# A change to a kernel

A Trainium2 kernel in raw Bass. Each change is traced through the code before it is run; then its result is given, and at the end why.

## The inputs

From the reference program:

~~~python
D_MODEL = 1024
BATCH = 1
SEQ = 256
DEPTH = 2
HEAD_DIM = 64
SCALE = HEAD_DIM ** -0.5
ROPE_THETA = 10000.0
NORM_EPS = 1e-5
BAND = 128
A_HEADS = 8
A_KV_HEADS = 2
A_GROUP = A_HEADS // A_KV_HEADS
CMP_BLOCK = 32
CMP_STRIDE = 16
CMP_HIDDEN = 256
SEL_BLOCK = 64
SEL_TOPK = 16
NSA_WINDOW = 512
NSA_QBLOCK = 64
N_BRANCH = 3
B_HEADS = 8
B_KV_HEADS = 2
B_GROUP = B_HEADS // B_KV_HEADS
B_WINDOW = 128
C_HEADS = 16
C_PATTERNS = ((128, 1), (512, 4), (2048, 16))
A_Q = A_HEADS * HEAD_DIM
A_KV = A_KV_HEADS * HEAD_DIM
A_GATES = A_HEADS * N_BRANCH
B_Q = B_HEADS * HEAD_DIM
B_KV = B_KV_HEADS * HEAD_DIM
EVEN_IN = A_Q + 6 * A_KV + A_GATES + B_Q + 2 * B_KV
EVEN_MIX = A_Q + B_Q
ODD_IN = 3 * C_HEADS * HEAD_DIM
ODD_MIX = C_HEADS * HEAD_DIM
FFN_HIDDEN = -(-8 * D_MODEL // (3 * 256)) * 256
N_EVEN = (DEPTH + 1) // 2
N_ODD = DEPTH // 2
D_HEAD = 64
GRID_W = 64
Q_BLOCK = 128
RMS_EPS = 1e-6
H_A = D_MODEL // (2 * D_HEAD)
WIN_R = 8
WIN_C = 16
H_B = D_MODEL // (2 * D_HEAD)
def setup_inputs(seed=0):
    out = dict(first_inputs(seed))
    for name, value in second_inputs(seed + 1).items():
        if name != "x":
            out[name + "_2"] = value
    return out
def setup_inputs(seed=0):
    import zlib
    import numpy as np
    out = dict(_drawn_inputs(seed))
    spreads = {}
    factors = {'attn_norm': 4.511,
     'final_norm': 2.747,
     'cmp_pe_k': 8.0,
     'cmp_pe_v': 7.512,
     'sinks': 6.771,
     'gq_a_2': 6.423,
     'gk_a_2': 6.609,
     'rpb_a_2': 3.394,
     'gq_b_2': 8.0,
     'gk_b_2': 8.0,
     'g_cq_2': 8.0,
     'g_ckv_2': 5.942,
     'gq_c_2': 8.0,
     'gk_c_2': 8.0,
     'gq_d_2': 13.576,
     'lam_q1_2': 36.768,
     'lam_k1_2': 64.0,
     'lam_q2_2': 2.699,
     'lam_k2_2': 37.957,
     'gk_d_2': 4.001,
     'g_sub_d_2': 8.0}
    for name, (base, spread) in spreads.items():
        noise = np.random.default_rng([zlib.crc32(name.encode()), seed]).standard_normal(out[name].shape)
        drawn = base * np.exp(spread * noise) if base else spread * noise
        out[name] = __import__('jax').numpy.asarray(drawn.astype(out[name].dtype))
    for name, factor in factors.items():
        out[name] = (out[name] * factor).astype(out[name].dtype)
    return out
~~~

## The kernel

This version passes the check below. Parts that the changes do not touch are left out, as marked.

~~~python
import numpy as np
import concourse.bass as bass
from concourse import mybir
from contextlib import ExitStack
F32 = mybir.dt.float32
F32R = mybir.dt.float32r
BF16 = mybir.dt.bfloat16
ALU = mybir.AluOpType
ACT = mybir.ActivationFunctionType
AX = mybir.AxisListType
P = 128
T = 256
NT = T // P
D = 1024
KT = D // P
HD = 64
# ... lines 17 to 21 left out
MLA_D = 96
# ... lines 23 to 45 left out
    def projection(name, which=None):
# ... lines 47 to 91 left out
BANK = {d: 2 * (d % 2) for d in range(_d)}
# ... lines 93 to 129 left out
DVE_0 = [("KS",), ("D", 3), ("lo", 2, 1), ("lo", 2, 2), ("BT", 1), ("lo", 2, 3), ("D", 4), ("BT", 0), ("X", 0, 0),
# ... lines 131 to 135 left out
         ("SC", 5, 0), ("X", 6, 0), ("X", 6, 1), ("RQ", 0), ("SC", 5, 1), ("RK",), ("SC", 6, 0), ("X", 7, 0),
         ("X", 7, 1), ("ML", 0), ("D", 8), ("SC", 6, 1), ("ML", 1), ("SC", 7, 0), ("X", 8, 0), ("X", 8, 1),
         ("RQ", 1), ("SC", 7, 1), ("X", 9, 0), ("SC", 8, 0), ("X", 9, 1), ("SC", 8, 1), ("lo", 5, 1), ("X", 10, 0),
         ("X", 10, 1), ("SC", 9, 0), ("ML", 2), ("SC", 9, 1), ("ML", 3), ("X", 11, 0), ("X", 11, 1), ("SC", 10, 0),
         ("ML", 4), ("SC", 10, 1), ("SC", 11, 0), ("SC", 11, 1), ("ML", 5), ("lo", 5, 2), ("ML", 6), ("lo", 5, 3),
# ... lines 141 to 171 left out
DVE_1 = [("lo", 2, 0), ("lo", 2, 1), ("take", 0), ("lo", 2, 2), ("ROT", 0), ("take", 1), ("ROT", 1), ("lo", 2, 3),
         ("lo", 3, 0), ("lo", 3, 1), ("X", 0, 0), ("lo", 3, 2), ("X", 0, 1), ("take", 2), ("D", 5), ("D", 1),
         ("lo", 3, 3), ("X", 1, 0), ("SC", 0, 0), ("lo", 4, 0), ("lo", 4, 1), ("SC", 0, 1), ("X", 1, 1),
         ("lo", 4, 2), ("SC", 1, 0), ("SC", 1, 1), ("lo", 4, 3), ("take", 3), ("X", 2, 0), ("X", 2, 1), ("ROT", 3),
         ("X", 3, 0), ("X", 3, 1), ("SC", 2, 0), ("lo", 5, 0), ("SC", 2, 1), ("SC", 3, 0), ("lo", 5, 1),
         ("SC", 3, 1), ("take", 4), ("ROT", 4), ("ML", 0), ("lo", 5, 2), ("lo", 5, 3), ("X", 4, 0), ("X", 4, 1),
         ("D", 3), ("ML", 1), ("ML", 2), ("SC", 4, 0), ("X", 5, 0), ("D", 7), ("X", 5, 1), ("SC", 4, 1),
         ("lo", 6, 0), ("X", 6, 0), ("X", 6, 1), ("SC", 5, 0), ("SC", 5, 1), ("SC", 6, 0), ("take", 5), ("X", 7, 0),
         ("SC", 6, 1), ("X", 7, 1), ("ML", 3), ("lo", 6, 1), ("SC", 7, 0), ("SC", 7, 1), ("lo", 6, 2), ("ML", 4),
# ... lines 181 to 206 left out
DVE_2 = [("RD",), ("GT",), ("lo", 2, 0), ("take", 0), ("lo", 2, 1), ("RED", "qa"), ("lo", 2, 2), ("lo", 2, 3), ("take", 1),
         ("SCL", "qa"), ("lo", 3, 0), ("lo", 3, 1), ("lo", 3, 2), ("RED", "ka"), ("take", 2), ("SCL", "ka"),
         ("lo", 3, 3), ("lo", 4, 0), ("lo", 4, 1), ("lo", 5, 0), ("X", 0, 0), ("X", 0, 1), ("lo", 5, 1), ("take", 3),
         ("D", 1), ("X", 1, 0), ("X", 1, 1), ("RED", "qb"), ("SC", 0, 0), ("D", 3), ("SC", 0, 1), ("take", 4),
         ("lo", 5, 2), ("X", 2, 0), ("RED", "kb"), ("lo", 5, 3), ("SC", 1, 0), ("SC", 1, 1), ("SCL", "kb"),
         ("ROT", "kb", 0), ("X", 2, 1), ("SCL", "qb"), ("lo", 6, 0), ("lo", 6, 1), ("gt", 5), ("ROT", "qb", 0),
         ("ROT", "qb", 1), ("X", 3, 0), ("SC", 2, 0), ("X", 3, 1), ("SC", 2, 1), ("lo", 6, 2), ("X", 4, 0),
         ("lo", 6, 3), ("SC", 3, 0), ("X", 4, 1), ("SC", 3, 1), ("GM", 0), ("gt", 6), ("lo", 7, 0), ("SC", 4, 0),
         ("X", 5, 0), ("X", 5, 1), ("D", 5), ("SC", 4, 1), ("MP", 0), ("lo", 7, 1), ("SC", 5, 0), ("MP", 1),
         ("X", 6, 0), ("ML", 0), ("ML", 1), ("X", 6, 1), ("SC", 5, 1), ("lo", 7, 2), ("SC", 6, 0), ("MP", 2),
         ("MP", 3), ("X", 7, 0), ("X", 7, 1), ("ML", 2), ("SC", 6, 1), ("ML", 3), ("GM", 1), ("MP", 4), ("MP", 5), ("SC", 7, 0),
         ("SC", 7, 1), ("ML", 4), ("ML", 5), ("lo", 7, 3), ("MP", 6), ("MP", 7), ("ML", 6), ("ML", 7), ("lo", 8, 0),
# ... lines 219 to 237 left out
ACT_3 = [("take", 0), ("hi", 2, 0), ("LAMX",), ("hi", 2, 1), ("hi", 2, 2), ("hi", 2, 3), ("hi", 3, 0), ("hi", 3, 1),
         ("take", 1), ("SQ", "qd"), ("hi", 4, 0), ("LH", 0), ("hi", 5, 0), ("hi", 5, 1), ("hi", 5, 2), ("take", 2),
         ("SQ", "kd"), ("LH", 1), ("hi", 5, 3), ("take", 3), ("take", 4), ("SQ", "qc"), ("D", 0), ("hi", 6, 0),
         ("SQ", "kc"), ("hi", 6, 1), ("D", 2), ("E", 0, 0), ("E", 0, 1), ("hi", 6, 2), ("take", 5), ("C", 0, 1),
         ("hi", 6, 3), ("hi", 7, 0), ("E", 1, 0), ("E", 1, 1), ("E", 2, 0), ("hi", 7, 1), ("D", 6), ("OD", 0),
         ("E", 2, 1), ("D", 4), ("gt", 6, 0), ("hi", 7, 2), ("C", 1, 1), ("E", 3, 0), ("D", 8), ("E", 3, 1),
         ("hi", 7, 3), ("D", 10), ("hi", 8, 0), ("E", 4, 0), ("C", 2, 1), ("hi", 8, 1), ("E", 4, 1), ("hi", 8, 2),
         ("OD", 1), ("hi", 8, 3), ("OD", 2), ("C", 3, 1), ("E", 5, 0), ("E", 5, 1), ("C", 4, 0), ("hi", 9, 0),
         ("hi", 9, 1), ("C", 4, 1), ("OD", 3), ("E", 6, 0), ("gt", 7, 0), ("E", 6, 1), ("SILU",), ("C", 5, 0),
         ("C", 5, 1), ("E", 7, 0), ("E", 7, 1), ("C", 6, 0), ("C", 6, 1), ("OH", 0), ("C", 7, 0), ("MH", 4),
         ("OH", 1), ("C", 7, 1), ("MH", 5), ("MH", 6), ("hi", 9, 2), ("MH", 7), ("hi", 9, 3)]
DVE_3 = [("GT",), ("take", 0), ("LAMD",), ("lo", 2, 0), ("LS",), ("lo", 2, 1), ("lo", 2, 2), ("LSC",), ("lo", 2, 3),
         ("take", 1), ("LAMS",), ("lo", 3, 0), ("lo", 3, 1), ("RED", "qd"), ("LL", 0), ("lo", 4, 0), ("lo", 5, 0),
         ("SCL", "qd"), ("lo", 5, 1), ("take", 2), ("ROT", "qd"), ("RED", "kd"), ("lo", 5, 2), ("LL", 1),
# ... lines 252 to 259 stand in the diff
         ("X", 7, 1), ("ODG",), ("MP", 4), ("ON", 0), ("SC", 7, 0), ("ON", 1), ("SC", 7, 1), ("OL", 0), ("MP", 5), ("ML", 4),
         ("OL", 1), ("lo", 8, 1), ("lo", 8, 2), ("MP", 6), ("ML", 5), ("lo", 8, 3), ("lo", 9, 0), ("ML", 6),
         ("MP", 7), ("ML", 7), ("lo", 9, 1), ("lo", 9, 2), ("lo", 9, 3)]
POOL_3 = [("POW", "lora"), ("POW", "qd"), ("POW", "kd"), ("POW", "kc"), ("POW", "qc"), ("ODP",)]
number("norm6", range(4))
for _kind, *_at in PE_3:
    if _kind == "F":
        number("lora", _at)
# ... lines 268 to 277 left out
for _name, _n in [("ident", 128), ("gain0", KT), ("gain4", KT), ("gain5", KT), ("masks", 1152), ("cmask", 32), ("rope", 256), ("rope_q", 256), ("rope_ax", 256),
                  ("rope_mla", 128), ("rope_part", 64), ("fold", 64)]:
# ... lines 280 to 283 left out
for _name, _n in [("gq_a_2", 64), ("gk_a_2", 64), ("gq_b_2", 64), ("gk_b_2", 64), ("g_cq_2", 256), ("g_ckv_2", 128),
                  ("gq_c_2", 96), ("gk_c_2", 96), ("gq_d_2", 64), ("gk_d_2", 64), ("sinks", 8), ("lam_q1_2", 64),
# ... lines 286 to 289 left out
def net(nc, a, out):
    ctx = ExitStack()
    sems = {}
    def sem(name):
        if name not in sems:
            sems[name] = ctx.enter_context(nc.semaphore(name))
        return sems[name]
    BASE = 16896
    cursor = [BASE]
    def place(name, shape, dtype=F32, at=None):
        size = 2 if dtype == BF16 else 4
        for n in shape[1:]:
            size *= n
        where = cursor[0] if at is None else at
        t = nc.alloc_sbuf_tensor_at(name, shape, dtype, offset=where)
# ... lines 305 to 317 left out
    gtab = place("gtab", [P, NT, 4, HD])
# ... lines 319 to 323 left out
    small = place("small", [P, 736])
# ... lines 325 to 329 left out
    tmp = place("tmp", [P, 1536])
# ... lines 331 to 353 left out
    rope, rope_q, rope_ax = rt("rope", HD), rt("rope_q", HD), rt("rope_ax", HD)
    rope_mla, rope_part = rt("rope_mla", 32), rt("rope_part", 16)
    cmask = tab("cmask").rearrange("p (t c) -> p t c", t=NT)
    masks = tab("masks").rearrange("p (m c) -> p m c", m=3)
    gain = lambda n: gains[:, GAIN[n][0]:GAIN[n][0] + GAIN[n][1]]
    sinks = gain("sinks")
    zw = lambda w: z[:, 0:NT * w].rearrange("p (t n) -> p t n", t=NT)
    z0, z1, z2, z3 = zw(2072), zw(3072), zw(2304), zw(1952)
    gT = z[:, 4608:6656].rearrange("p (k t) -> p k t", k=KT)
    heads = lambda ap, w=HD: ap.rearrange("p t (h d) -> p t h d", d=w)
    kd = extra[:, 0:2560].rearrange("p (t h c d) -> p t h c d", t=NT, h=10, c=2)
# ... lines 365 to 372 left out
    lo_kv = extra[:, 1536:3584].rearrange("p (t n) -> p t n", t=NT)
    kcat = hA[:, :, 0:768].rearrange("p t (h d) -> p t h d", d=MLA_D)
    h1v = hA[:, 0, 512:1024].rearrange("p (f u h c) -> p f u h c", f=2, u=2, h=4)
    h1 = tmp[:, 1024:1280]
    sig = tmp[:, 1280:1408]
# ... lines 378 to 384 left out
    tm = lambda h, w=HD: tmp[:, 0:NT * h * w].rearrange("p (t h d) -> p t h d", t=NT, h=h)
# ... lines 386 to 388 left out
    tmp_kb = tmp[:, 1024:1280].rearrange("p (t h d) -> p t h d", t=NT, h=2)
    tmp_heads = lambda ap: tm(ap.shape[2], ap.shape[3])
    bc = lambda ap, shape: ap.to_broadcast(shape)
    ss, ms, rstd = small[:, 0:4], small[:, 4:6], small[:, 6:8]
    halfs = small[:, 8:72]
    hss, hrs = small[:, 72:136], small[:, 136:200]
    lora_ss, lora_rs = small[:, 248:252], small[:, 252:256]
    gates = small[:, 200:248].rearrange("p (t h b) -> p t h b", t=NT, h=8)
    esink = small[:, 280:296].rearrange("p (h t) -> p h t", t=NT)
    lam = small[:, 296:300]
    cm, cden, cfac = small[:, 300:316], small[:, 316:332], small[:, 332:348]
# ... lines 400 to 405 stand in the diff
    h1k = small[:, 604:664].rearrange("p (f n) -> p f n", f=2)
    kcT = small[:, 664:694]
    H1, KC, VC = OB + 1, 0, 64
    NORM_ORDER = {0: 0, 1: 1, 2: 2, 3: 3, 5: 4, 6: 5}
    NORM_EVENTS = {"ss": 4, "ms": 2, "rstd": 2, "h": 4}
    def norm_sem(what, k):
        return sem(f"norm4_{what}" if k == 4 else f"norm_{what}")
# ... lines 413 to 428 left out
    def unit_parts(n):
        name, c, k0, ks, w = UNITS[n]
        s = w_raw[:, n % RING, 0:ks * w].rearrange("p (k n) -> p k n", k=ks)
        rows = slice(k0 * P, (k0 + ks) * P)
        if name[:2] == "gu":
            src = a["w_gate_up"][int(name[2])][rows].rearrange("(k p) n -> p k n", p=P)
# ... lines 435 to 438 left out
        src = a[name][0][rows].rearrange("(k p) n -> p k n", p=P)
# ... lines 440 to 449 left out
    PREP = {
# ... lines 451 to 456 left out
        "prep3": [("qd", i) for i in range(4)] + [("kd", i) for i in range(4)]
        + [("qc", i) for i in range(8)] + [("kc", i) for i in range(8)],
    }
    BLOCK = {s: {key: n for n, key in enumerate(blocks)} for s, blocks in PREP.items()}
    def source(kind, i, t):
# ... lines 462 to 466 left out
        w, buf, lo = {"qp": (P, z0, 0), "qr": (P, hA, 0), "bq": (P, z0, 1304), "q": (P, z1, 0), "k": (P, z1, 1024),
                      "qa": (P, z2, 0), "ka": (P, z2, 512), "qb": (P, z2, 1536), "qd": (P, z3, 416),
                      "kd": (P, z3, 928), "qc": (MLA_D, lo_q, 0), "kc": (MLA_D, hA, 0)}[kind]
        return buf[:, t, lo + i * w:lo + (i + 1) * w]
    def pair_row(stage, kind, h):
        lo = HD * (h % 2)
        return reg[lo:lo + HD, BLOCK[stage][kind, h // 2], :]
    def dup_row(stage, kind, h, like):
        lo = HD * (like % 2)
        return reg[lo:lo + HD, BLOCK[stage][kind, h], :]
# ... lines 477 to 483 left out
    def instances(stage):
        out = []
        if stage == "attn0":
            for q, br, odd in ((q, br, odd) for q, br in BRANCHES_0 for odd in range(2)):
                    h = 2 * q + odd
                    kk, vlo = (("ks", 896), ("kw", 1152))[br]
                    out.append(dict(q=pair_row("prep0", "qr", h), k=dup_row("prep0", kk, h // 4, h),
                                    bias=mask_rows(0), v=(z0, vlo + HD * (h // 4), HD), causal=True, half=h % 2,
                                    pair=h // 2, first=br == 0, last=False, gate=(h, br + 1)))
            for h in range(8):
                out.append(dict(q=pair_row("prep0", "bq", h), k=dup_row("prep0", "bk", h // 4, h),
                                bias=mask_rows(1), v=(z0, 1944 + HD * (h // 4), HD), causal=True, half=h % 2,
                                pair=4 + h // 2, first=True, last=True, sink=h))
        if stage == "attn1":
            for h in range(16):
                out.append(dict(q=pair_row("prep1", "q", h), k=pair_row("prep1", "k", h), bias=mask_rows(2),
                                v=(z1, 2048 + HD * h, HD), causal=True, half=h % 2, pair=h // 2, first=True,
                                last=True))
        if stage == "attn2":
            for h in range(8):
                out.append(dict(q=pair_row("prep2", "qa", h), k=pair_row("prep2", "ka", h), bias=bias_rows(h),
                                v=(z2, 1024 + HD * h, HD), causal=False, half=h % 2, pair=h // 2, first=True,
                                last=True))
            for h in range(8):
                out.append(dict(q=pair_row("prep2", "qb", h), k=dup_row("prep2", "kb", h // 4, h), bias=None,
                                v=(z2, 2176 + HD * (h // 4), HD), causal=False, half=h % 2, pair=4 + h // 2,
                                first=True, last=True))
        if stage == "attn3":
            for h in range(8):
                out.append(dict(q=pair_row("prep3", "qd", h), k=pair_row("prep3", "kd", h), bias=None,
                                v=(z3, 1440 + P * (h // 2), P), causal=False, half=0, pair=h // 2,
                                first=True, last=True, lam=h % 2 == 1, diff=True))
            for h in range(8):
                out.append(dict(q=reg[0:MLA_D, BLOCK["prep3"]["qc", h], :], k=reg[0:MLA_D, BLOCK["prep3"]["kc", h], :],
                                bias=None, v=(lo_kv, P * h + HD, HD), causal=False, half=h % 2, pair=4 + h // 2,
# ... lines 519 to 559 left out
               6: ("w_in_o_2", 4), 7: ("w_in_o_2", 5), 8: ("w_out_o_2", 0), 9: ("w_out_o_2", 1)}
    DENSE_3 = {0: (DENSE["w_in_o_2"],), 1: (DENSE["w_in_o_2"] + 1,), 2: (DENSE["w_in_o_2"] + 2,),
               3: (DENSE["w_cq_b_2"], DENSE["w_cq_b_2"] + 1), 4: (DENSE["w_ckv_b_2"], DENSE["w_ckv_b_2"] + 1),
               5: (DENSE["w_in_o_2b"],)}
    def unit_3(c, k):
        return FIRST[CHUNK_3[c]] + k
    def dest_3(c):
        if c in (3, 4):
# ... lines 568 to 574 stand in the diff
        flat = reg[:, b:b + n // T, :].rearrange("p b t -> p (b t)")
        return flat.rearrange("p (t h d) -> p t h d", t=NT, d=w)
    def heads_of(name):
        return {"qd": heads(z3[:, :, 416:928]), "kd": heads(z3[:, :, 928:1440]), "qc": heads(lo_q, MLA_D), "kc": kcat}[name]
    def turned(stage, j):
        return j | 1 if INST[stage][j].get("diff") else j
    def product_of(stage, p):
# ... lines 582 to 584 left out
        lo = 1024 if stage == "attn2" else 0
        return tmp[:, lo + (p % 2) * T:lo + (p % 2) * T + T]
# ... lines 587 to 600 left out
    def _(sp):
# ... lines 602 to 613 left out
        for c in range(2):
            for t in range(NT):
                sp.wait_ge(acc_free[t], DENSE["w_out_o_2"] + c + 1)
                cols = slice(c * 512, c * 512 + 512)
                sp.dma_start(out[0, t * P:(t + 1) * P, cols], x[:, t, cols]).then_inc(sem("stored"), 16)
        sp.wait_ge(sem("stored"), 64)
    @block.gpsimd
    def _(pool):
        g = nc.gpsimd
        chain = [0]
        def link(ins):
            chain[0] += 1
            ins.then_inc(sem("pool_chain"), 1)
            pool.wait_ge(sem("pool_chain"), chain[0])
# ... lines 628 to 647 left out
        for t in range(NT):
            pool.wait_ge(acc_free[t], DENSE["w_in_e"] + 2)
            src = z0[:, t, 512:768].rearrange("p (h d) -> p h d", d=HD)
            for c in range(2):
                ins = g.tensor_copy(kd[:, t, 0:4, c, :], src)
# ... lines 653 to 659 left out
        for part, heads_ in enumerate((range(EARLY), range(EARLY, 8))):
            for half in range(2):
                for u in range(6):
                    dr = u - 2 - half
                    src = bass.AP(rp.tensor, rp.offset + 15 * 31 * heads_[0] + (dr + 7) * 31 + 15 - 63,
                                  [[1, 64], [15 * 31, len(heads_)], [1, 64]])
                    pool.dma_start(bias_parts[part][64 * half:64 * half + 64, :, u, :], src)\
                        .then_inc(sem("bias_in"), 16)
                    n_bias += 16
        def window(h):
            for half in range(2):
                part = bias_parts[h >= EARLY][64 * half:64 * half + 64, h - EARLY * (h >= EARLY)]
# ... lines 672 to 677 left out
            pool.sem_inc(sem("bias_ready"), 1)
# ... lines 679 to 689 left out
        for what, at in POOL_2:
# ... lines 691 to 704 left out
    def _(act):
# ... lines 706 to 717 left out
        def load_gain(k, wait, dst=None):
# ... lines 719 to 722 left out
            act.dma_start(gb[:, :] if dst is None else dst, src.partition_broadcast(P))\
               .then_inc(sem(f"gain{k}_in"), 16)
        def square(k, t, c, ready, count):
            act.wait_ge(ready, count)
            cols = slice(c * 512, c * 512 + 512)
            n.activation(hA[:, t, cols], x[:, t, cols], ACT.Square, scale=D ** -0.5,
                         accum_out=ss[:, 2 * t + c:2 * t + c + 1]).then_inc(norm_sem("ss", k), 1)
# ... lines 730 to 746 left out
        def drain(stage, fills):
            for k in fills:
                f = FILL[stage, k]
                if f % 2 == 0:
                    act.wait_ge(t_filled, f + 1)
                    rows = MLA_D if stage == "prep3" and k >= 4 else P
                    n.activation(reg[0:rows, 2 * k:2 * k + 2, :].rearrange("p b t -> p (b t)"),
                                 ps[0:rows, TB, :], ACT.Copy).then_inc(t_drained[0], 1)
        def take(name, c, dst, dense=None, done=None):
# ... lines 756 to 762 left out
            n.activation(dst[0][:, 0, lo:lo + w], ps[:, BANK[d], 0:w], ACT.Copy, scale=factor).then_inc(acc_free[0], 1)
# ... lines 764 to 792 left out
        def mix_high(stage, e):
# ... lines 794 to 797 left out
            elif stage == "attn3" and p - PAIR0[stage] < 4:
# ... lines 799 to 801 left out
                n.activation(od_sq_pair[:, k, :], ps[:, OB + p % 2, 0:T], ACT.Square).then_inc(mix_hi, 1)
# ... lines 803 to 811 left out
        def square_0(t):
            act.wait_ge(sem(f"x{t}_in"), 16)
            for c in range(2):
                cols = slice(c * 512, c * 512 + 512)
                n.activation(prob[:, 2 + c, :], x[:, t, cols], ACT.Square, scale=D ** -0.5,
                             accum_out=ss[:, 2 * t + c:2 * t + c + 1]).then_inc(norm_sem("ss", 0), 1)
# ... lines 818 to 833 left out
        def exponents(stage, j):
# ... lines 835 to 840 left out
            n.activation(prob[:, i % 4, 0:w], src[:, 0:w], ACT.Exp, bias=negm[:, i, 0:1], scale=sign,
                         accum_out=den[:, i, 0:1])
            n.activation(prob[:, i % 4, 256:512], src[:, 256:512], ACT.Exp, bias=negm[:, i, 1:2], scale=sign,
                         accum_out=den[:, i, 1:2]).then_inc(exp_ready, 1)
# ... lines 845 to 862 left out
        def compressed_values():
# ... lines 864 to 867 left out
            n.activation(kcT, ps[:, b, KC:KC + 2 * CMP], ACT.Copy, scale=SCALE).then_inc(sem("kc_sb"), 1)
# ... lines 869 to 872 left out
        def heads_0():
            for what, *at in ACT_0:
# ... lines 875 to 880 left out
                elif what == "GEXP":
                    for t in range(NT):
                        act.wait_ge(acc_free[t], DENSE["w_in_e"] + 3)
                    n.activation(small[:, 200:248].rearrange("p (t n) -> p t n", t=2), z0[:, :, 1280:1304], ACT.Exp,
                                 scale=-1.0).then_inc(sem("gate_exp"), 1)
# ... lines 886 to 892 left out
                elif what == "HX":
                    act.wait_ge(t_filled, FILL["HT", 0] + 1)
                    n.activation(sig, ps[:, TB + FILL["HT", 0] % 2, 0:128], ACT.Exp, scale=-1.0).then_inc(sem("h1_exp"), 1)
# ... lines 896 to 946 left out
        def square_final(t, c):
            act.wait_ge(acc_free[t], DENSE["down1"] + c + 1)
            n.activation(prob[:, 2 * t + c, :], x[:, t, c * 512:c * 512 + 512], ACT.Square, scale=D ** -0.5,
                         accum_out=ss[:, 2 * t + c:2 * t + c + 1]).then_inc(norm_sem("ss", 4), 1)
        def square_gained(t, c):
            act.wait_ge(sem("x_gained"), 2 * t + c + 1)
            n.activation(probT[:, 2 * t + c, :], hA[:, t, c * 512:c * 512 + 512], ACT.Square, scale=D ** -0.5,
                         accum_out=ss_final[:, 2 * t + c:2 * t + c + 1]).then_inc(norm_sem("ss", 5), 1)
        def tokens_final(t):
# ... lines 956 to 958 left out
            for c in range(2):
                cols = slice(c * 512, c * 512 + 512)
                n.activation(x[:, t, cols], hA[:, t, cols], ACT.Copy, scale=rstd_final[:, t:t + 1])\
# ... lines 962 to 978 left out
        def squares(name, src, count):
            act.wait_ge(sem(name + "_in"), 1)
            n.activation(tmp_heads(src), src, ACT.Square).then_inc(sem(name + "_sq"), 1)
# ... lines 982 to 984 left out
        def squares_2(name):
# ... lines 986 to 992 left out
            n.activation(dst, src, ACT.Square).then_inc(sem(name + "_sq"), 1)
# ... lines 994 to 1003 left out
        def heads_2():
            for what, *at in ACT_2:
# ... lines 1006 to 1019 left out
                elif what == "RR":
                    act.wait_ge(sem("factor_sum"), 1)
                    n.activation(rstd_row, ps[:, OB + 1, 0:T], ACT.Copy, scale=0.5).then_inc(sem("factor_row"), 1)
# ... lines 1023 to 1036 left out
            for d, buf, lo, w in dest_3(c):
                n.activation(buf[:, 0, lo:lo + w], ps[:, BANK[d], 0:w], ACT.Copy).then_inc(acc_free[0], 1)
        def squares_3(name):
            if name == "kc":
                act.wait_ge(sem("kcat"), 1)
                act.wait_ge(sem("qd_ms"), 1)
                act.wait_ge(sem("kd_ms"), 1)
            else:
# ... lines 1045 to 1051 stand in the diff
            act.wait_ge(t_filled, f + 1)
            n.activation(reg[0:rows, 2 * k:2 * k + 2, :].rearrange("p b t -> p (b t)"), ps[0:rows, TB + f % 2, :],
                         ACT.Copy).then_inc(t_drained[f % 2], 1)
        def heads_3():
            for what, *at in ACT_3:
                if what == "hi":
                    split(unit_3(*at) + 1)
                elif what == "take":
# ... lines 1060 to 1067 left out
                                 ps[:, TB + f % 2, :], ACT.Copy).then_inc(sem("lora_hi"), 1)
                elif what == "SQ":
                    squares_3(at[0])
                elif what == "D":
                    drain_3(at[0])
                elif what == "E":
                    exponents("attn3", 2 * at[0] + at[1])
                elif what == "C":
                    transposed("attn3", 2 * at[0] + at[1])
                elif what == "OD":
                    if at[0] == 0:
                        act.wait_ge(sem("kcat"), 1)
                        act.wait_ge(t_filled, max(FILL["prep3", k] for k in range(4)) + 1)
                    mix_high("attn3", 2 * at[0] + 1)
                elif what == "gt":
                    c = at[0] - 6
                    act.wait_ge(units_used, LAST[CHUNK_3[at[0]]])
                    n.activation(gT[:, 4 * c:4 * c + 2, :].rearrange("p b t -> p (b t)"),
                                 ps[:, BANK[DENSE["gate_o"]], :], ACT.Copy).then_inc(acc_free[0], 1)
                elif what == "SILU":
                    for t in range(NT):
                        act.wait_ge(acc_free[t], DENSE["gate_o"] + 2)
# ... lines 1090 to 1101 left out
    def _(dve):
# ... lines 1103 to 1105 left out
        def link(ins):
            chain[0] += 1
            ins.then_inc(sem("dve_chain"), 1)
            dve.wait_ge(sem("dve_chain"), chain[0])
        def signal(ins, name, k=1):
# ... lines 1111 to 1121 left out
        def stats(k, t, eps, pieces):
            dve.wait_ge(norm_sem("ss", k), norm_at("ss", k) + pieces)
            v.scalar_tensor_tensor(out=ms[:, t:t + 1], in0=ss[:, 2 * t:2 * t + 1], scalar=eps,
                                   in1=ss[:, 2 * t + 1:2 * t + 2], op0=ALU.add, op1=ALU.add)\
             .then_inc(norm_sem("ms", k), 1)
        def scale(k, t, q, dst=None, g=None):
            dve.wait_ge(norm_sem("rstd", k), norm_at("rstd", k) + t + 1)
            if t == 0 and q == 0:
                dve.wait_ge(sem(f"gain{k}_in"), 16)
            cols = slice(q * 512, q * 512 + 512)
            v.scalar_tensor_tensor(out=(hA if dst is None else dst)[:, t, cols], in0=x[:, t, cols],
                                   scalar=rstd[:, t:t + 1], in1=(gb if g is None else g)[:, cols],
# ... lines 1134 to 1139 left out
        def gained(k, fill, column):
# ... lines 1141 to 1145 left out
            v.tensor_tensor(raw_block(k, fill), ps[:, TB + f % 2, :].rearrange("p (b t) -> p b t", b=4),
                            bc(column[:, kt:kt + 4].unsqueeze(2), [P, 4, P]), ALU.mult).then_inc(t_drained[f % 2], 1)
# ... lines 1148 to 1151 left out
        def norm_first(k, eps, pieces):
            stats(k, 0, eps, pieces)
            scale(k, 0, 0)
            scale(k, 0, 1)
        def norm_second(k, eps):
            stats(k, 1, eps, 4)
            for q in range(2):
                scale(k, 1, q)
# ... lines 1160 to 1162 left out
        def drain(stage, fills):
            for k in fills:
                f = FILL[stage, k]
                if f % 2:
                    dve.wait_ge(t_filled, f + 1)
                    rows = MLA_D if stage == "prep3" and k >= 4 else P
                    v.tensor_copy(reg[0:rows, 2 * k:2 * k + 2, :].rearrange("p b t -> p (b t)"),
                                  ps[0:rows, TB + 1, :]).then_inc(t_drained[1], 1)
# ... lines 1171 to 1187 left out
        def add(name, t, c):
# ... lines 1189 to 1191 left out
            cols = slice(c * 512, c * 512 + 512)
            v.tensor_tensor(x[:, t, cols], x[:, t, cols], ps[:, BANK[d] + t, :], ALU.add)\
# ... lines 1194 to 1246 left out
        def masked(stage, j):
# ... lines 1248 to 1253 left out
            for t in range(NT):
                w = P * (t + 1) if it["causal"] else T
                cols = slice(256 * t, 256 * t + w)
# ... lines 1257 to 1292 left out
        def rope_1(c):
# ... lines 1294 to 1297 left out
            dve.sem_inc(sem("qk1_ready"), 1)
# ... lines 1299 to 1338 left out
        dve.sem_inc(sem("q0_ready"), 1)
# ... lines 1340 to 1379 left out
        def keys_0(chunks, at, row, ready):
            wait_taken("w_in_e", chunks)
            rotate(heads(z0[:, :, at:at + P]), [kd[:, :, row:row + 2, 0, :], kd[:, :, row:row + 2, 1, :]], rope, 2, 32)
            dve.sem_inc(sem(ready), 1)
        def queries_0(k):
# ... lines 1385 to 1387 left out
            dve.sem_inc(sem("bq_ready"), 1)
        def maximum_0(p, h):
# ... lines 1390 to 1394 left out
            elif h:
# ... lines 1396 to 1398 left out
                dve.sem_inc(max_ready, 2)
                v.tensor_tensor(esink[:, k:k + 2, :], negm[:, i:i + 2, :],
                                bc(sinks[:, k:k + 2].unsqueeze(2), [P, 2, 2]), ALU.add).then_inc(sem("sink_shift"), 1)
# ... lines 1402 to 1434 left out
        def compressed_scores():
            cs = cexp.rearrange("p (u t h o c) -> p u t h o c", u=2, t=2, h=2, o=2)
            for odd in range(2):
# ... lines 1438 to 1440 left out
                for u in range(2):
                    ins = v.tensor_tensor(cs[:, u, :, :, odd, :], sc[:, u, :, :, 0:CMP],
                                          bc(cmask[:, :, 0:CMP].unsqueeze(2), [P, 2, 2, CMP]), ALU.add)
# ... lines 1444 to 1446 left out
            link(v.tensor_reduce(out=cm, in_=ce, axis=AX.X, op=ALU.max))
            link(v.tensor_scalar(cm, cm, NEG / 2, None, ALU.max))
            signal(v.tensor_tensor(ce, ce, bc(cm.unsqueeze(2), [P, 16, CMP]), ALU.subtract), "cmp_shift")
        def compressed_probs():
            dve.wait_ge(sem("cmp_exp"), 1)
            link(v.tensor_reduce(out=cden, in_=ce, axis=AX.X, op=ALU.add))
# ... lines 1453 to 1459 left out
            signal(v.tensor_tensor(pcmp.rearrange("p u t h c -> p (u t h) c")[:, :, 0:CMP], ce,
                                   bc(cfac.unsqueeze(2), [P, 16, CMP]), ALU.mult), "pcmp")
        def heads_0():
            for what, *at in DVE_0:
# ... lines 1464 to 1475 left out
                elif what == "SC":
# ... lines 1477 to 1494 left out
        def projection_out(name, index, k, eps):
            split(LAST[name, 1] + AHEAD)
            dve.wait_ge(units_used, LAST[name, 0])
            for t in range(NT):
                add(name, t, 0)
            dve.wait_ge(sem("out_first"), index)
            add(name, 0, 1)
# ... lines 1502 to 1507 left out
            add(name, 1, 1)
# ... lines 1509 to 1524 left out
        def tokens_gained(t):
            if t == 0:
                dve.wait_ge(sem("gain4_in"), 16)
            for c in range(2):
                cols = slice(c * 512, c * 512 + 512)
                v.tensor_tensor(hA[:, t, cols], x[:, t, cols], gb[:, cols], ALU.mult).then_inc(sem("x_gained"), 1)
        def stats_both(t):
            dve.wait_ge(norm_sem("ss", 4), 2 * t + 2)
            link(v.scalar_tensor_tensor(out=ms_final[:, t:t + 1], in0=ss[:, 2 * t:2 * t + 1], scalar=EPS_1,
                                        in1=ss[:, 2 * t + 1:2 * t + 2], op0=ALU.add, op1=ALU.add))
            dve.sem_inc(norm_sem("ms", 4), 1)
            dve.wait_ge(norm_sem("ss", 5), norm_at("ss", 5) + 2 * t + 2)
            link(v.scalar_tensor_tensor(out=ms_both[:, t:t + 1], in0=ms_final[:, t:t + 1], scalar=EPS_2,
                                        in1=ss_final[:, 2 * t:2 * t + 1], op0=ALU.mult, op1=ALU.add))
            v.tensor_tensor(ms[:, t:t + 1], ms_both[:, t:t + 1], ss_final[:, 2 * t + 1:2 * t + 2], ALU.add)\
# ... lines 1540 to 1548 left out
        tokens_gained(1)
        gained(5, 2, gain5)
        gained(5, 3, gain5)
        low_raw(5, 2)
        low_raw(5, 3)
        stats_both(1)
        def head_stats(name, at, H, w, src):
            dve.sem_inc(sem(name + "_in"), 1)
# ... lines 1557 to 1564 stand in the diff
            dve.wait_ge(sem(name + "_rstd"), 1)
            r_ = hrs[:, at:at + NT * H].rearrange("p (t h) -> p t h", t=NT)
            link(v.tensor_tensor(src, src, bc(r_.unsqueeze(3), [P, NT, H, w]), ALU.mult))
            if g is not None:
                for t in range(NT):
                    ins = v.tensor_tensor(src[:, t], src[:, t], bc(g.unsqueeze(1), [P, H, w]), ALU.mult)
                link(ins)
        def gain_tables(c, s, table_, g, half, blocks, scale):
            w = 2 * half * blocks
            dst_c, dst_s = gtab[:, :, c, :], gtab[:, :, s, :]
            v.tensor_tensor(dst_c, table_[:, :, 0, :], bc(g[:, 0:w].unsqueeze(1), [P, NT, w]), ALU.mult)
            for b in range(blocks):
                for h in range(2):
                    o, i = b * 2 * half + h * half, b * 2 * half + (1 - h) * half
                    ins = v.tensor_tensor(dst_s[:, :, o:o + half], table_[:, :, 1, o:o + half],
                                          bc(g[:, i:i + half].unsqueeze(1), [P, NT, half]), ALU.mult)
            link(ins)
            if scale != 1.0:
                v.tensor_scalar(dst_c, dst_c, scale, None, ALU.mult)
                link(v.tensor_scalar(dst_s, dst_s, scale, None, ALU.mult))
        def rotate_axial(src, dst, c, s, H):
            cos, sin = gtab[:, :, c, :], gtab[:, :, s, :]
            t_ = tm(H).rearrange("p t h (b c) -> p t h b c", b=4)
            s_ = src.rearrange("p t h (b c) -> p t h b c", b=4)
            for b in range(4):
                ins = v.tensor_tensor(t_[:, :, :, b, :], s_[:, :, :, b ^ 1, :],
                                      bc(sin[:, :, 16 * b:16 * b + 16].unsqueeze(2), [P, NT, H, 16]), ALU.mult)
            link(ins)
            link(v.tensor_tensor(src, src, bc(cos.unsqueeze(2), [P, NT, H, HD]), ALU.mult))
            for d_ in dst:
                link(v.tensor_tensor(d_, src, tm(H), ALU.add))
# ... lines 1596 to 1603 left out
        def scale_2(name):
            if name == "qa":
                head_scale("qa", 0, 8, HD, qa, gain("gq_a_2"))
                dve.sem_inc(sem("qa_ready"), 1)
            elif name == "ka":
                head_scale("ka", 16, 8, HD, ka, gain("gk_a_2"))
                dve.sem_inc(sem("ka_ready"), 1)
            elif name == "qb":
                head_scale("qb", 32, 8, HD, qb)
            else:
                head_scale("kb", 48, 2, HD, kb)
        def rotate_2(name, k):
            if name == "qb":
                half = qb[:, :, 4 * k:4 * k + 4, :]
                rotate_axial(half, [half], 0, 1, 4)
                dve.sem_inc(sem("qb_ready"), 1)
            else:
                rotate_axial(kb, [kb_dup[:, :, :, 0, :], kb_dup[:, :, :, 1, :]], 2, 3, 2)
                dve.sem_inc(sem("kb_ready"), 1)
        def heads_2():
            for what, *at in DVE_2:
# ... lines 1625 to 1628 left out
                elif what == "RED":
                    lo, H, sq = {"qa": (0, 8, tmp_heads(qa)), "ka": (16, 8, tmp_heads(ka)), "qb": (32, 8, tmp_heads(qb)),
                                 "kb": (48, 2, tmp_kb)}[at[0]]
                    head_sums(at[0], lo, H, HD, sq)
                    if at[0] == "qa":
                        link(v.tensor_scalar(gain("gq_a_2"), gain("gq_a_2"), SCALE, None, ALU.mult))
                elif what == "GT":
                    gain_tables(0, 1, rope_ax, gain("gq_b_2"), 16, 2, SCALE)
                    gain_tables(2, 3, rope_ax, gain("gk_b_2"), 16, 2, 1.0)
                elif what == "SCL":
                    scale_2(at[0])
                elif what == "ROT":
# ... lines 1641 to 1645 left out
                elif what == "SC":
                    scaled("attn2", *at)
                elif what == "GM":
                    dve.wait_ge(sem("gates2_tanh"), at[0] + 1)
                    g = 4 * at[0]
                    v.scalar_tensor_tensor(out=gT[:, g:g + 4, :], in0=gate_tanh[:, g:g + 4, :], scalar=1.0,
                                           in1=gT[:, g:g + 4, :], op0=ALU.add, op1=ALU.mult)\
                     .then_inc(sem("gates2_ready"), 1)
                elif what == "gt":
                    dve.wait_ge(units_used, LAST["w_in_e_2", at[0]])
                    dve.wait_ge(sem("factor_row"), 1)
                    for b in range(2):
                        g = 4 * (at[0] - 5) + 2 * b
                        sums = ps[:, BANK[DENSE["gate_e"]] + b, :].rearrange("p (k t) -> p k t", k=2)
                        v.tensor_tensor(gT[:, g:g + 2, :], sums, bc(rstd_row.unsqueeze(1), [P, 2, T]), ALU.mult)\
# ... lines 1661 to 1673 left out
        def lora_stats():
            for t in range(NT):
                dve.wait_ge(acc_free[t], DENSE["w_in_o_2"] + 1)
            for t in range(NT):
                for k, (lo, w) in enumerate(((0, 256), (256, 128))):
                    link(v.tensor_tensor_reduce(out=tmp[:, 0:w], in0=z3[:, t, lo:lo + w], in1=z3[:, t, lo:lo + w],
                                                scale=1.0 / w, scalar=0.0, op0=ALU.mult, op1=ALU.add,
                                                accum_out=lora_ss[:, 2 * t + k:2 * t + k + 1]))
            signal(v.tensor_scalar(lora_ss, lora_ss, EPS_2, None, ALU.add), "lora_ms")
        def lora_scale():
            dve.wait_ge(sem("lora_rstd"), 1)
            for t in range(NT):
                for k, (lo, w, gn) in enumerate(((0, 256, "g_cq_2"), (256, 128, "g_ckv_2"))):
                    ins = v.scalar_tensor_tensor(out=z3[:, t, lo:lo + w], in0=z3[:, t, lo:lo + w],
                                                 scalar=lora_rs[:, 2 * t + k:2 * t + k + 1], in1=gain(gn),
                                                 op0=ALU.mult, op1=ALU.mult)
            signal(ins, "lora_ready")
        def lambda_dots():
            for k in range(2):
                link(v.tensor_tensor_reduce(out=tmp[:, 0:HD], in0=gain(f"lam_q{k + 1}_2"), in1=gain(f"lam_k{k + 1}_2"),
                                            scale=1.0, scalar=0.0, op0=ALU.mult, op1=ALU.add,
                                            accum_out=ldot[:, k:k + 1]))
            dve.sem_inc(sem("lam_dots"), 1)
        def lambda_out():
            dve.wait_ge(sem("lam_exp"), 1)
            link(v.tensor_tensor(lam[:, 3:4], lam[:, 1:2], lam[:, 0:1], ALU.subtract))
            link(v.tensor_scalar(lam[:, 2:3], lam[:, 3:4], -LAM_INIT, None, ALU.add))
        def gains_3():
# ... lines 1702 to 1707 stand in the diff
        def keys_c():
# ... lines 1709 to 1721 stand in the diff
                ins = v.tensor_tensor(src[:, t], src[:, t], bc(gain(f"g{name[0]}_c_2").unsqueeze(1), [P, 8, MLA_D]),
# ... lines 1723 to 1729 stand in the diff
        def drain_3(k):
            f = FILL["prep3", k]
            rows = MLA_D if k >= 4 else P
            dve.wait_ge(t_filled, f + 1)
            v.tensor_copy(reg[0:rows, 2 * k:2 * k + 2, :].rearrange("p b t -> p (b t)"), ps[0:rows, TB + f % 2, :])\
             .then_inc(t_drained[f % 2], 1)
        def heads_3():
            for what, *at in DVE_3:
# ... lines 1738 to 1748 left out
                    lambda_out()
                elif what == "GT":
                    gains_3()
                elif what == "LL":
                    f, two = FILL["lora", at[0]], slice(2 * at[0], 2 * at[0] + 2)
                    dve.wait_ge(sem("lora_hi"), at[0] + 1)
                    v.tensor_tensor(lr_lo[:, two, :].rearrange("p b t -> p (b t)"), ps[:, TB + f % 2, :],
# ... lines 1756 to 1762 stand in the diff
                    gain_3(at[0])
                elif what == "ROT":
                    rotate_3(at[0])
                elif what == "KCAT":
                    keys_c()
                elif what == "D":
                    drain_3(at[0])
                elif what == "X":
                    maximum("attn3", 2 * at[0] + at[1])
                elif what == "SC":
                    scaled("attn3", *at)
                elif what == "gt":
# ... lines 1775 to 1778 left out
                elif what == "ODMS":
                    dve.wait_ge(sem("od_sum"), 1)
                    v.tensor_scalar(od_rstd, ps[:, SUM, 0:8], 1.0 / P, EPS_2, ALU.mult, ALU.add)\
                     .then_inc(sem("od_ms"), 1)
                elif what == "DG":
                    dve.wait_ge(sem("od_rstd"), 1)
                    for hf in range(2):
                        v.tensor_tensor(od_sq[:, hf, :].rearrange("p (k c) -> p k c", c=P),
                                        bc(ident.unsqueeze(1), [P, 4, P]),
                                        bc(od_rstd[:, 4 * hf:4 * hf + 4].unsqueeze(2), [P, 4, P]), ALU.mult)\
# ... lines 1789 to 1813 left out
    def _(pe):
# ... lines 1815 to 1821 left out
        def transpose_blocks(stage, fills):
            for k in fills:
                f = FILL[stage, k]
                open_fill(f)
                for b, (kind, i) in enumerate(PREP[stage][2 * k:2 * k + 2]):
                    for t in range(NT):
                        src = source(kind, i, t)
                        ins = m.transpose(ps[0:src.shape[1], TB + f % 2, b * T + t * P:b * T + t * P + P], src, ident)
# ... lines 1830 to 1905 left out
        def gate_unit(name, c, dense, k):
# ... lines 1907 to 1913 left out
            for b in range(4):
                o = ps[:, BANK[dense] + b // 2, T * (b % 2):T * (b % 2) + T]
                cols = slice(b * P, b * P + P)
# ... lines 1917 to 1924 left out
        def ffn(layer):
# ... lines 1926 to 1941 left out
            for c in range(1, FT // 2):
# ... lines 1943 to 1946 left out
                for u in range(FIRST[f"gu{layer}", c], LAST[f"gu{layer}", c]):
                    pe.wait_ge(lo_ready, SPLIT[u])
                    wh, wl = halves(u)
                    for i in range(2):
                        for gate in range(2):
                            bank = GU_BANKS[c % 2][i] + gate
                            both = ps[:, bank, :].rearrange("p (s t) -> p s t", s=2)
                            cols = slice(256 * gate + P * i, 256 * gate + P * i + P)
# ... lines 1955 to 1970 left out
            def down(j, t, which=range(2)):
                u = FIRST[f"down{layer}", j]
                wh, wl = halves(u)
                for half in which:
                    cols = slice(half * 512, half * 512 + 512)
# ... lines 1976 to 1979 left out
            for half in range(2):
                pe.wait_ge(gu_summed, (layer + 1) * PAIRS - 1 + half)
# ... lines 1982 to 2018 left out
        def weighted(stage, j0):
# ... lines 2020 to 2029 left out
            for kt in range(NT):
                for j in used:
                    i, it, p = i0 + j, inst[j], inst_pair(stage, j)
                    buf, lo, w = it["v"]
                    rows = slice(64 * it["half"], 64 * it["half"] + w)
                    cols = slice(P, T) if kt and it["causal"] else slice(0, T)
# ... lines 2036 to 2311 left out
        def heads_3():
            for what, *at in PE_3:
# ... lines 2314 to 2317 left out
                elif what == "prep":
                    pe.wait_ge(sem(("qd", "kd", "qc", "qc", "kc", "kc")[at[0] // 2] + "_ready"), 1)
# ... lines 2320 to 2344 left out
def rotation(angles, signs, scale=1.0):
# ... lines 2346 to 2394 left out
~~~

## The check

Each version is built for the chip and then run in the instruction-level simulator with its race detector on. The run must end, and the outputs must be finite and agree with the reference within bounds. A version can fail by a data race, a semaphore race, a deadlock, NaN or inf, wrong values, a read of memory that it has not written, or a refusal by the build. The simulator fills memory that was never written with NaN and refuses most reads of bytes that still belong to an earlier tile. The race detector takes semaphore waits and drains, with what follows from them, as order. Queue order serves between TensorE's matmuls and transposes, except in the row-tile case below; on another engine it does not order a compute instruction's write after an earlier compute instruction's read, whatever the distance. It also counts as data races, when nothing orders them, two engines on one PSUM bank and 32-partition quadrant, reads included; two matmuls from different row tiles of one tiling mode into one bank and quadrant; and two Pool instructions in which different Q7 cores both read or both write the same 16 partitions, the cores being counted from each operand's start partition. A wait on an engine's compute instruction covers its earlier compute instructions. Most reads of SBUF or PSUM bytes last written under another tensor's name are refused, padding included.

## Change 1, to the kernel above

~~~diff
--- before.py
+++ after.py
@@ -252,8 +252,8 @@
          ("take", 3), ("D", 1), ("SCL", "kd"), ("take", 4), ("ROT", "kd"), ("KCAT",), ("lo", 5, 3), ("lo", 6, 0),
          ("RED", "kc"), ("RED", "qc"), ("X", 0, 0), ("X", 0, 1), ("SCL", "kc"), ("SC", 0, 0), ("D", 3), ("SC", 0, 1),
          ("take", 5), ("X", 1, 0), ("lo", 6, 1), ("SCL", "qc"), ("X", 1, 1), ("GN", "qc"), ("lo", 6, 2),
-         ("ROT", "qc"), ("X", 2, 0), ("lo", 6, 3), ("SC", 1, 0), ("X", 2, 1), ("SC", 1, 1), ("GN", "kc"),
-         ("gt", 6, 1), ("lo", 7, 0), ("ROT", "kc"), ("X", 3, 0), ("D", 5), ("X", 3, 1), ("SC", 2, 0), ("lo", 7, 1),
+         ("ROT", "qc"), ("X", 2, 0), ("lo", 6, 3), ("SC", 1, 0), ("X", 2, 1), ("SC", 1, 1),
+         ("gt", 6, 1), ("lo", 7, 0), ("X", 3, 0), ("D", 5), ("X", 3, 1), ("SC", 2, 0), ("lo", 7, 1),
          ("SC", 2, 1), ("D", 9), ("X", 4, 0), ("SC", 3, 0), ("SC", 3, 1), ("X", 4, 1), ("SC", 4, 0), ("lo", 7, 2),
          ("SC", 4, 1), ("X", 5, 0), ("lo", 7, 3), ("X", 5, 1), ("lo", 8, 0), ("SC", 5, 0), ("SC", 5, 1), ("X", 6, 0),
          ("X", 6, 1), ("gt", 7, 1), ("D", 7), ("D", 11), ("SC", 6, 0), ("ODMS",), ("SC", 6, 1), ("DG",), ("X", 7, 0),
@@ -400,6 +400,9 @@
     od_rstd = small[:, 696:704]
     cexp = small[:, 352:592]
     ss_final, ms_final, rstd_final, ms_both = small[:, 704:708], small[:, 708:710], small[:, 710:712], small[:, 712:714]
+    shared_ss = small[:, 200:202]
+    k_rope_mla = gtab[:, :, 0:2, 0:32]
+    k_rope_part = gtab[:, :, 0:2, 32:48]
     gate_tanh = hA[:, :, :].rearrange("p t (k n) -> p (t k) n", n=T)
     diag_row, rstd_row = tab("masks")[:, 0:T], tab("masks")[:, T:2 * T]
     nsink, ldot = small[:, 592:600], small[:, 600:602]
@@ -568,7 +571,7 @@
             buf, n = (lo_q, 768) if c == 3 else (lo_kv, 1024)
             return [(d, buf, lo, w) for d, (lo, w) in zip(DENSE_3[c], cut(0, n))]
         return [(DENSE_3[c][0], z3, *COLS["w_in_o_2"][0][3 if c == 5 else c])]
-    SQ_3 = {"qd": (16, 1024, HD), "kd": (20, 1024, HD), "qc": (8, 1536, MLA_D), "kc": (16, 1536, MLA_D)}
+    SQ_3 = {"qd": (16, 1024, HD), "kd": (20, 1024, HD), "qc": (8, 1536, MLA_D), "kc": (16, 1024, HD)}
     AT_3 = {"qd": 0, "kd": 16, "qc": 32, "kc": 48}
     def squares_of(name):
         b, n, w = SQ_3[name]
@@ -1045,7 +1048,8 @@
                 d = DENSE_3[{"qd": 1, "kd": 2, "qc": 3}[name]][-1]
                 for t in range(NT):
                     act.wait_ge(acc_free[t], d + 1)
-            n.activation(squares_of(name), heads_of(name), ACT.Square).then_inc(sem(name + "_sq"), 1)
+            n.activation(squares_of(name), heads_of(name)[:, :, :, 0:SQ_3[name][2]], ACT.Square)\
+             .then_inc(sem(name + "_sq"), 1)
         def drain_3(k):
             f = FILL["prep3", k]
             rows = MLA_D if k >= 4 else P
@@ -1557,8 +1561,10 @@
             head_sums(name, at, H, w, tmp_heads(src))
         def head_sums(name, at, H, w, sq):
             dve.wait_ge(sem(name + "_sq"), 1)
-            link(v.tensor_reduce(out=hss[:, at:at + NT * H].rearrange("p (t h) -> p t h", t=NT), in_=sq, axis=AX.X,
-                                 op=ALU.add))
+            sums = hss[:, at:at + NT * H].rearrange("p (t h) -> p t h", t=NT)
+            link(v.tensor_reduce(out=sums, in_=sq, axis=AX.X, op=ALU.add))
+            if name == "kc":
+                link(v.tensor_tensor(sums, sums, bc(shared_ss.unsqueeze(2), [P, NT, H]), ALU.add))
             signal(v.tensor_scalar(hss[:, at:at + NT * H], hss[:, at:at + NT * H], 1.0 / w, EPS_2, ALU.mult, ALU.add),
                    name + "_ms")
         def head_scale(name, at, H, w, src, g=None):
@@ -1702,6 +1708,16 @@
             link(v.tensor_scalar(gain("gq_c_2"), gain("gq_c_2"), float(MLA_D) ** -0.5, None, ALU.mult))
             link(v.tensor_scalar(gain("gq_d_2"), gain("gq_d_2"), SCALE, None, ALU.mult))
             link(v.tensor_scalar(gsub[:, :], gsub[:, :], 1.0 - LAM_INIT, None, ALU.mult))
+            for q_, k_, table_, rows, cols, turn in (("gq_c_2", "gk_c_2", rope_mla, k_rope_mla, slice(0, 64), 64),
+                                                     ("gq_d_2", "gk_d_2", rope_part, k_rope_part, slice(16, 64), 0)):
+                v.tensor_tensor(gain(q_)[:, cols], gain(q_)[:, cols], gain(k_)[:, cols], ALU.mult)
+                half = rows.shape[3] // 2
+                g = gain(k_)[:, turn:turn + 2 * half]
+                v.tensor_tensor(rows[:, :, 0, :], table_[:, :, 0, :], bc(g.unsqueeze(1), [P, NT, 2 * half]), ALU.mult)
+                for h in range(2):
+                    ins = v.tensor_tensor(rows[:, :, 1, h * half:h * half + half], table_[:, :, 1, h * half:h * half + half],
+                                          bc(g[:, (1 - h) * half:(2 - h) * half].unsqueeze(1), [P, NT, half]), ALU.mult)
+                link(ins)
         def take_3(c):
             for d, buf, lo, w in dest_3(c):
                 take(d, buf, lo, w, LAST[CHUNK_3[c]] if c else LAST["w_in_o_2", 0])
@@ -1709,13 +1725,26 @@
             for t in range(NT):
                 dve.wait_ge(acc_free[t], DENSE["w_ckv_b_2"] + 2)
             v.tensor_copy(kcat[:, :, :, 0:64], lo_kv.rearrange("p t (h d) -> p t h d", d=128)[:, :, :, 0:64])
-            link(v.tensor_copy(kcat[:, :, :, 64:96], bc(z3[:, :, 384:416].unsqueeze(2), [P, NT, 8, 32])))
             dve.sem_inc(sem("kcat"), 1)
+            shared = z3[:, :, 384:416]
+            for t in range(NT):
+                link(v.tensor_tensor_reduce(out=tmp[:, 0:32], in0=shared[:, t, :], in1=shared[:, t, :], scale=1.0,
+                                            scalar=0.0, op0=ALU.mult, op1=ALU.add, accum_out=shared_ss[:, t:t + 1]))
+            turned_ = tmp[:, 0:64].rearrange("p (t d) -> p t d", t=NT)
+            for h in range(2):
+                ins = v.tensor_tensor(turned_[:, :, 16 * h:16 * h + 16], shared[:, :, 16 - 16 * h:32 - 16 * h],
+                                      k_rope_mla[:, :, 1, 16 * h:16 * h + 16], ALU.mult)
+            link(ins)
+            link(v.tensor_tensor(shared, shared, k_rope_mla[:, :, 0, :], ALU.mult))
+            link(v.tensor_tensor(kcat[:, :, :, 64:96], bc(shared.unsqueeze(2), [P, NT, 8, 32]),
+                                 bc(turned_.unsqueeze(2), [P, NT, 8, 32]), ALU.add))
         def scale_3(name):
             if name in ("qd", "kd"):
-                head_scale(name, AT_3[name], 8, HD, heads_of(name), gain(f"g{name[0]}_d_2"))
+                head_scale(name, AT_3[name], 8, HD, heads_of(name), gain("gq_d_2") if name == "qd" else None)
             else:
                 head_scale(name, AT_3[name], 8, MLA_D, heads_of(name))
+                if name == "kc":
+                    dve.sem_inc(sem("kc_ready"), 1)
         def gain_3(name):
             src = heads_of(name)
             for t in range(NT):
@@ -1723,7 +1752,7 @@
                                       ALU.mult)
             link(ins)
         def rotate_3(name):
-            lo, w, table_ = (0, 16, rope_part) if name in ("qd", "kd") else (64, 32, rope_mla)
+            lo, w, table_ = {"qd": (0, 16, rope_part), "kd": (0, 16, k_rope_part), "qc": (64, 32, rope_mla)}[name]
             src = heads_of(name)[:, :, :, lo:lo + w]
             rotate(src, [src], table_, 8, w // 2)
             dve.sem_inc(sem(name + "_ready"), 1)
@@ -1756,7 +1785,7 @@
                                     lr_hi[:, two, :].rearrange("p b t -> p (b t)").bitcast(F32), ALU.subtract)\
                      .then_inc(t_drained[f % 2], 1)
                 elif what == "RED":
-                    head_sums(at[0], AT_3[at[0]], 8, SQ_3[at[0]][2], squares_of(at[0]))
+                    head_sums(at[0], AT_3[at[0]], 8, MLA_D if at[0] == "kc" else SQ_3[at[0]][2], squares_of(at[0]))
                 elif what == "SCL":
                     scale_3(at[0])
                 elif what == "GN":
~~~

### Trace

1. Hunks in order.
- `DVE_3`: `("GN", "kc")` and `("ROT", "kc")` go.
- New views: `shared_ss` = `small[:, 200:202]`; `k_rope_mla` and `k_rope_part` = columns 0:32 and 32:48 of rows 0:2 of `gtab`.
- `SQ_3["kc"]` changes from (16, 1536, 96) to (16, 1024, 64).
- The ACT squares read only the first `SQ_3[name][2]` columns.
- `head_sums` adds `shared_ss` for `kc`.
- `gains_3` folds the k gains into the q gains and builds the two k tables.
- `keys_c` signals `kcat` after the first copy, then sums, rotates and writes columns 64:96.
- `scale_3`: kd takes no gain; kc signals `kc_ready`.
- `rotate_3`: a table per name.
- `RED` passes width 96 for kc.

2. Do the removed entries take a signal away? `rotate_3` used to increment `kc_ready` for kc. The PE waits `sem(... "_ready"), 1` for kc fills. The new `dve.sem_inc(sem("kc_ready"), 1)` follows `head_scale`, which for `g` None ends with `link(v.tensor_tensor(src, src, ...))`. The scaled keys have therefore completed, and the count is again 1.

3. New views. `gates` occupies `small[:, 200:248]` and belongs to stage 0. The next named range, `lora_ss`, starts at 248, so columns 200:202 are clear of it. `hss` for kc is 72+48 to 72+64 = 136, the end of its range. The stage-2 tables in `gtab` are read only by DVE, in `gain_tables` and `rotate_axial`, where links cover the reads. Overwriting them in stage 3 on DVE is ordered.

4. Squares region. For kc, n//T = 4, giving `reg` blocks 16..19 and a view of [128, 2, 8, 64]. The ACT input `heads_of("kc")[:, :, :, 0:64]` has the same shape. Blocks 16..19 held the qd squares, and `act.wait_ge(sem("qd_ms"), 1)` covers the reader. Draining k=8 into blocks 16 and 17 needs a kc transpose, hence `kc_ready`, hence the finished kc sums. The region is ordered.

5. Gains arithmetic. For `gq_c_2`, columns 0:64 take gk; k's columns 64:96 get gk through `k_rope_mla` with `turn` 64 and half 16. For the part table, `g = gk_d[0:16]`, half 8, and the q columns 16:64 take gk. The sine rows use the gain of the opposite half (h=0 takes g[half:2*half]), which is the gain of the element being swapped in. kd: normalised, then rotated with the gained table; its columns 16:64 are ungained, compensated in q. The dot products keep their value. The gq writes follow linked scalings, and the closing `link(ins)` completes them.

6. Kc norm. The sum over 64 columns plus the raw squares of `z3[:, t, 384:416]`, divided by 96, is the full head mean square. Both reductions precede the in-place product on `shared` and are linked. Applying the reciprocal root after rotation commutes with it. `turned_` uses `tmp[:, 0:64]`, written after `ROT kd`'s linked use and before `X 0 0`. Values hold.

7. The move of the `kcat` signal. Before: an unlinked `tensor_copy` to columns 0:64, then `link(v.tensor_copy(kcat[:, :, :, 64:96], ...))`, then `sem_inc`. The link made DVE wait on `dve_chain` for the second copy, which covers the first. After:
`v.tensor_copy(kcat[:, :, :, 0:64], ...)`
`dve.sem_inc(sem("kcat"), 1)`
Does anything between them wait for the copy? Nothing does: the copy carries no `then_inc` and no link. The Trainium skill's PSUM page states that a sequencer-only increment waits only for earlier instructions to be dispatched, not completed, and so is no completion signal. `kcat` can reach 1 while DVE still writes hA.

8. Who reads on it? `squares_3("kc")` waits `kcat` ≥ 1, `qd_ms` ≥ 1 and `kd_ms` ≥ 1, then runs Square over `heads_of("kc")[..., 0:64]`, the very bytes being written. `RED qd` and `RED kd` precede `KCAT` in `DVE_3`, so their signals cannot cover the copy. Could an earlier ACT entry cover it? `SQ kc` follows `SQ qc`, `D 0` and `hi 6 0`. `SQ qc` waits `acc_free` for the accumulators, which KCAT itself awaits. `D 0` waits the fill of qd, whose `qd_ready` comes from `ROT qd`, ahead of KCAT. `hi 6 0` waits within `split`, whose lines are left out; the first DVE increment that would cover the copy comes either from the next `link` inside KCAT (`dve_chain`, waited on by DVE only) or from `lo 5 3`. Only a ring rule forcing unit 5,3 to be consumed before `hi 6 0` would help, and no printed line shows that.

9. Do other raw increments in the file follow unlinked work? `stats_both` writes `link(...)` before its `sem_inc`; `lambda_dots`, `rotate_2` via `rotate_axial`, and the new `kc_ready` all follow a link. The moved one stands apart. `OD` entry 0 waits on `kcat` too, but later fills probably cover the copy by then.

10. Remaining: operand shapes. `bc(shared.unsqueeze(2), [P, NT, 8, 32])` and `bc(turned_.unsqueeze(2), ...)` match the output of [128, 2, 8, 32]; all in SBUF fp32. Columns 64:96 written by DVE are disjoint from the ACT reads of 0:64. `SCL kc` follows the writes on DVE behind a link. Nothing else fails.

11. Weighing: values, counts and regions close. The one open place is the increment of `kcat` with DVE's copy of columns 0:64 still in flight, read by ACT's Square. The race does not need a special schedule to be reported, since no wait orders the pair. The doubt lies in the unseen `split` waits. The forecast is a data race on `hA` between DVE's copy and ACT's Square.

Verdict before the run: it fails with a data race (chance of passing: 14 in 100).

### Result

The version failed with a data race.

~~~text
RaceCondition: Single-core race (core 0)
READ(hA_66) without proper synchronization with prior op WRITE(hA_66) which is DVE instruction #1026, but this READ is only synchronized with DVE instructions through #1025.
Prior Instruction I-4435 : DVE TensorCopy wait:S[acc_free_1]>=35 out=[dt.float32@hA_66_set:[[2048, 128], [1024, 2], [96, 8], [1, 64]]] in=[dt.float32@extra_68_set+1536:[[3584, 128], [128, 16], [1, 64]]] 
Current Instruction I-2436 : ACT Activation wait:S[kd_ms]>=1 out=[dt.float32@reg_69_set+4096:[[6144, 128], [1, 1024]]] in=[dt.float32@hA_66_set:[[2048, 128], [1024, 2], [96, 8], [1, 64]], 0, 1, 0] func=ActivationFunctionType.Square  update:S[kc_sq]++1
~~~

## Trying a fix

Steps 7 and 8 found it: the write in the message is DVE's TensorCopy #1026 of `kcat` columns 0:64, the read is ACT's Square that updates `kc_sq`, synchronized only through #1025. A repair can make the copy complete before `dve.sem_inc(sem("kcat"), 1)`; a link on the copy does so.

~~~diff
--- before.py
+++ after.py
@@ -1725,5 +1725,5 @@
             for t in range(NT):
                 dve.wait_ge(acc_free[t], DENSE["w_ckv_b_2"] + 2)
-            v.tensor_copy(kcat[:, :, :, 0:64], lo_kv.rearrange("p t (h d) -> p t h d", d=128)[:, :, :, 0:64])
+            link(v.tensor_copy(kcat[:, :, :, 0:64], lo_kv.rearrange("p t (h d) -> p t h d", d=128)[:, :, :, 0:64]))
             dve.sem_inc(sem("kcat"), 1)
             shared = z3[:, :, 384:416]
~~~

With the link, DVE waits on `dve_chain` for the copy before it raises `kcat`, so the Square and ACT's `OD` entry 0 both follow the copy. `chain[0]` counts the extra increment itself and `kcat` still reaches 1. The added wait needs only the copy, so no deadlock arises. What remains is a second fault that the first hid, in the tables, in `tmp` or in later reads of `hA` and `z3`; the trace found these ordered. Chance of passing: 84 in 100.

The patched version passed the check.

The run confirms that a link on the copy closes the race and that no second fault shows; the patched version was not run on a chip. The link cures the fault and keeps every part of the change. `OD` entry 0 still waits for `kcat` at 1, which no longer stands for the end of `keys_c`. A second increment at the end of `keys_c`, with `OD` entry 0 waiting for 2, would make that order explicit.

## Why change 1 failed

The rule comes from the Trainium skill's PSUM page: a sequencer-only increment waits for earlier instructions to be dispatched, not completed, while an increment on the engine instruction fires at completion. Before the change, the linked copy to columns 64:96 stood in front of the `sem_inc`, and its wait on `dve_chain` covered the earlier copy too.

A chip could be harmed: Square may read stale keys and spoil the norm (not run).

The trace in hindsight. The cause is right; steps 7 and 8 decided it. One supporting remark is inexact.

Step 8: "`SQ qc` waits `acc_free` for the accumulators, which KCAT itself awaits". The code waits for `DENSE["w_cq_b_2"]` + 2 there, while KCAT waits for `DENSE["w_ckv_b_2"] + 2`, another count of the same semaphores. Neither covers the copy.

Step 9's "later fills probably cover the copy by then" holds, though not through `OD` 0's own fill wait: that names fills 0 to 3, the qd and kd blocks, readied before `KCAT`. One cover comes from `D 6`, ahead of `OD` 0 in `ACT_3`: its fill needs `qc_ready`, which DVE signals in `ROT qc`, after the links in `keys_c`. In the patched version that same path covers the later writes of `keys_c`, which `kcat` at 1 does not.

Step 8 left the `split` waits open; the message settles that they did not order the read.

To carry over. When a raw `sem_inc` is moved up past a linked instruction, check that the instruction now just before it is itself waited for, or carries the increment. Then check every consumer of that semaphore for which of the writes it needs.
